# A change to a kernel

A Trainium2 kernel in raw Bass. Each change is traced through the code before it is run; then its result is given, and at the end why.

## The inputs

From the reference program:

~~~python
D_MODEL = 1024
BATCH = 1
SEQ = 512
DEPTH = 2
N_META = 16
ATT_HEAD_DIM = 64
ATT_HEADS = D_MODEL // ATT_HEAD_DIM
ATT_KV_HEADS = ATT_HEADS // 8
ATT_WIDTH = ATT_HEADS * ATT_HEAD_DIM
ATT_KV_WIDTH = ATT_KV_HEADS * ATT_HEAD_DIM
WINDOW = 128
ATT_BLOCK = 128
ROT_DIM = ATT_HEAD_DIM // 4
ROPE_THETA = 500000.0
M_HEADS = 4
M_V_DIM = D_MODEL // M_HEADS
M_QK_DIM = M_V_DIM // 2
M_WIDTH = M_HEADS * M_V_DIM
M_QK_WIDTH = M_HEADS * M_QK_DIM
CHUNK = 64
CONV_K = 4
MIX_WIDTH = ATT_WIDTH + M_WIDTH
SPLIT_SIZES = (ATT_WIDTH, ATT_KV_WIDTH, ATT_KV_WIDTH, ATT_WIDTH,
               M_QK_WIDTH, M_QK_WIDTH, M_WIDTH, M_HEADS, M_HEADS, M_WIDTH, M_WIDTH)
IN_WIDTH = sum(SPLIT_SIZES)
EPS = 1e-6
NEG = -1e30
N_MEM = 256
NEG_INF = -1e30
Q_BLOCK = 128
DIFF_HEADS = 8
DIFF_QK_DIM = 64
DIFF_V_DIM = 2 * DIFF_QK_DIM
DIFF_QK_WIDTH = 2 * DIFF_HEADS * DIFF_QK_DIM
DIFF_WIDTH = DIFF_HEADS * DIFF_V_DIM
DIL_GROUPS = ((128, 1), (512, 4), (2048, 16))
DIL_HEADS = 4
N_BRANCH = 3
def setup_inputs(seed=0):
    out = dict(first_inputs(seed))
    for name, value in second_inputs(seed + 1).items():
        if name != "x":
            out[name + "_2"] = value
    return out
def setup_inputs(seed=0):
    import zlib
    import numpy as np
    out = dict(_drawn_inputs(seed))
    spreads = {}
    factors = {'norm_g': 6.82,
     'attn_q_norm_g': 8.0,
     'attn_k_norm_g': 8.0,
     'attn_sink': 8.0,
     'mlstm_conv_b': 8.0,
     'mlstm_b_i': 177.5,
     'mlstm_out_norm_g': 8.0,
     'g_norm_2': 4.167,
     'diff_lambda_2': 3.033,
     'g_mem_2': 8.0,
     'g_final_2': 22.687}
    for name, (base, spread) in spreads.items():
        noise = np.random.default_rng([zlib.crc32(name.encode()), seed]).standard_normal(out[name].shape)
        drawn = base * np.exp(spread * noise) if base else spread * noise
        out[name] = __import__('jax').numpy.asarray(drawn.astype(out[name].dtype))
    for name, factor in factors.items():
        out[name] = (out[name] * factor).astype(out[name].dtype)
    return out
~~~

## The kernel

This version passes the check below. Parts that the changes do not touch are left out, as marked.

~~~python
from contextlib import ExitStack
import numpy as np
import concourse.bass as bass
from concourse import mybir
F32 = mybir.dt.float32
BF16 = mybir.dt.bfloat16
F32R = mybir.dt.float32r
ALU = mybir.AluOpType
ACT = mybir.ActivationFunctionType
X = mybir.AxisListType.X
L = 528
ZC = 25720
# ... lines 13 to 15 left out
HALF = L // 2
TILES = [(0, 16), (16, 128), (144, 128), (272, 128), (400, 128)]
DIFF_LINE, DIL_LINES = 1024, (384, 256, 256)
LINE = DIFF_LINE + sum(DIL_LINES)
C_ID, C_R, C_BD, C_COS, C_SIN, C_RS, C_J, C_MA, C_MB, C_CT, C_M0, C_W = np.cumsum(
    [0, 128, 128, 128, 528, 528, 528, 128, 272, 144, 128, 128]).tolist()
LAM0 = [0.8 - 0.6 * float(np.exp(-0.3 * l)) for l in range(2)]
QSCALE = float(128 ** -0.5)
# ... lines 24 to 40 left out
class Ins:
# ... lines 42 to 44 left out
    def then_inc(self, name, *keys, by=1):
        self.eng.newest = (name, self.eng.sig.n.get(name, 0) + by)
        self.eng.sig.mark(name, (self.eng.newest, *keys), by)
        self.eng.open = False
        if self.real is not None:
            self.real.then_inc(self.eng.sig.sem[name], by)
        return self
class Eng:
    def __init__(self, e, name, sig):
        self.e, self.name, self.sig = e, name, sig
        self.seen, self.open, self.newest = {}, False, None
    def wait_ge(self, *keys):
        for k in keys:
            if self.e is None:
                self.sig.asked.add(k)
            elif self.sig.at[k] is not None:
                name, v = self.sig.at[k]
                if v > self.seen.get(name, 0):
                    self.e.wait_ge(self.sig.sem[name], v)
                    self.seen[name] = v
    def bar(self, name):
        assert not self.open, (self.name, name, "an increment is missing before the bar")
        self.sig.at["bar", name, self.name] = self.newest
    def matmul(self, o, a, b, start, stop):
        return Ins(self, self.e and self.e.matmul(o, a, b, start=start, stop=stop, skip_group_check=True))
    def transpose(self, o, a, i):
        return Ins(self, self.e and self.e.transpose(o, a, i))
    def activation(self, o, i, f, **kw):
        return Ins(self, self.e and self.e.activation(o, i, f, **kw))
    def tensor_tensor(self, o, a, b, op):
        return Ins(self, self.e and self.e.tensor_tensor(o, a, b, op))
# ... lines 76 to 79 left out
    def scalar_tensor_tensor(self, o, a, s, b, op0, op1):
        return Ins(self, self.e and self.e.scalar_tensor_tensor(out=o, in0=a, scalar=s, in1=b, op0=op0, op1=op1))
# ... lines 82 to 94 left out
    def dma_start(self, o, i):
        return Ins(self, self.e and self.e.dma_start(o, i))
def bars(name):
    return [("bar", name, e) for e in ENGINES]
# ... lines 99 to 108 left out
    return bass.AP(tensor=ap.tensor, offset=ap.offset + 127 * one,
                   ap=[[step, n], [128 * one, cols // 128], [-one, 128]])
# ... lines 111 to 215 left out
class Order:
# ... lines 217 to 219 left out
    def put(self, *step):
        self.o.append(step)
# ... lines 222 to 246 left out
    def proj(self, key, nid, T, u, h, last=None):
# ... lines 248 to 285 left out
    def block1(self, l):
        put, nid = self.put, l
# ... lines 288 to 312 left out
        def fill(s):
            later()
            for kind, a, b in SCHED1[s]:
# ... lines 316 to 330 left out
                self.proj((kind, l, a), nid, L, st["u"], a % 2)
                if kind == "cv":
# ... lines 333 to 344 left out
        if l == 0:
            put("lines")
        u = self.unit(1, l, 0)
        qk(0, u)
        put("vtr", l, g)
# ... lines 350 to 361 stand in the diff
            if 0 <= s - 1 < 32:
                put("sB", l, s - 1)
# ... lines 364 to 368 left out
                put("m_t", l)
            if s == 28:
# ... lines 371 to 387 stand in the diff
                c = h - 1
                u = self.unit(1, l, 4360 + 256 * c)
                for x in range(2):
                    self.proj(("go", l, 2 * c + x), nid, L, u, x)
                    put("goev", l, 2 * c + x)
# ... lines 393 to 396 left out
                for x in range(2):
                    self.proj(("gg", l, 2 * c + x), nid, L, u, x)
                    put("ggev", l, 2 * c + x, self.nsq())
                for j in range(5):
                    if h == 4 and j < 4:
                        put("ys", l, 2 * j)
                        put("ys", l, 2 * j + 1)
                    put("mB", l, c, j, self.nsq())
        put("hsc", l, 3)
        for k in range(8, 14):
            put("ys", l, k)
        if l == 1:
            put("memload", 0)
        add, flush = self.squares(1 + l)
# ... lines 411 to 436 left out
    def block2(self, l):
        put, nid = self.put, 2 + l
# ... lines 439 to 533 left out
        gr = self.gr
# ... lines 535 to 650 left out
def order():
# ... lines 652 to 655 left out
    add, flush = m.squares(0)
# ... lines 657 to 659 left out
    m.put("consts")
# ... lines 661 to 668 left out
def program(nc, I, out):
    with ExitStack() as ctx:
        sig = Signals()
        steps = order()
        def sb(name, cols, dt=F32, p=128):
            return ctx.enter_context(nc.sbuf_tensor(name, [p, cols], dt))
        def k8(ap):
            return ap.rearrange("p (k t) -> p k t", k=8)
        xT, hh, hl = k8(sb("xT", 8 * L)[:, :]), k8(sb("hh", 8 * L, F32R)[:, :]), k8(sb("hl", 8 * L, F32R)[:, :])
        ifh, ifl = sb("ifh", 128, F32R), sb("ifl", 128, F32R)
# ... lines 679 to 685 stand in the diff
        par = sb("par", 512)
        stat = sb("stat", 512)
        with nc.sbuf_tensor("Z", [128, ZC], F32) as Z:
            pass
        ZR = sb("ZR", ZC, F32R)
        NST, NCV = 2, 3
        stg = [sb(f"st{i}", 1024)[:, :] for i in range(NST)]
        cvh = [sb(f"ch{i}", 1024, F32R)[:, :] for i in range(NCV)]
        cvl = [sb(f"cl{i}", 1024, F32R)[:, :] for i in range(NCV)]
# ... lines 695 to 700 stand in the diff
            assert off + cols <= ZC
            return Z[0:p, off:off + cols]
        def zr(off, cols):
# ... lines 704 to 707 left out
        def ps1(key):
            return bank(held_by[key][0])
        def ps2(key):
            return PS[held_by[key][0] // 2][:, :, :]
        def tok(key, T):
            return ps2(key)[:, :, 0:HALF] if T == L else ps1(key)[:, 0:T]
# ... lines 714 to 725 left out
        def mb(c, w, p=128):
            return mskb[0:p, c - C_MA:c - C_MA + w]
# ... lines 728 to 747 left out
        YA1, MQK = k8(z(11040, 4224)), k8(z(15264, 4224))
        YA1r, MQKr = k8(zr(11040, 4224)), k8(zr(15264, 4224))
        MV = z(19488, 5160).rearrange("p (a h d) -> p a h d", a=5, h=4)
# ... lines 751 to 758 left out
        nm, dn, es, rc = (stat[:, 64 * i:64 * i + 64] for i in range(1, 5))
        RQ = stat[:, 320:400].rearrange("p (a h) -> p a h", a=5)
# ... lines 761 to 778 stand in the diff
        def window_parts(dst, src):
            d = windows(dst)
            return [(d[:, :, 0:16], src[:, 0:16].unsqueeze(1).to_broadcast([128, 3, 16])),
                    (d[:, :, 16:144], src[:, 16:400].rearrange("p (w c) -> p w c", w=3)),
                    (d[:, :, 144:272], src[:, 144:528].rearrange("p (w c) -> p w c", w=3))]
        def slot(k):
            return MQK[:, k // 2 + 4 * (k % 2), :]
# ... lines 786 to 840 left out
        def tensor_program(pe):
# ... lines 842 to 847 left out
            def acquire(key, ring, apart=False):
                n = turn_of.get(ring, 0)
                turn_of[ring] = n + 1
                banks = rings[ring][n % len(rings[ring])]
                for b in banks:
                    pe.wait_ge(*held[b])
                    held[b] = [("free", key, b - banks[0])] if apart else [("free", key)]
                held_by[key] = banks
# ... lines 856 to 859 left out
            def xt(k):
                acquire(("xt", k), "PA")
                ps = ps2(("xt", k))
# ... lines 863 to 865 left out
                pe.transpose(ps[:, 1, 0:16], meta[:, 128 * k:128 * k + 128], cst[0:16, C_ID:C_ID + 16]).then_inc(
                    "pe_x", ("full", ("xt", k)))
            def sqp(sid, k, n):
# ... lines 869 to 871 left out
                ps = ps2(key)
# ... lines 873 to 876 left out
            def proj(key, nid, T, u, h, last):
# ... lines 878 to 880 left out
                ps = [ps2(key)[:, j, 0:HALF] for j in range(2)] if T == L else [ps1(key)]
# ... lines 882 to 890 left out
            def proj_t(key, ring, nid, n, xof, u, last):
                acquire(key, ring)
                ps = ps1(key)
# ... lines 894 to 929 left out
            def lines():
                for c in range(0, LINE, 512):
                    key, w = ("line", c), min(512, LINE - c)
                    acquire(key, "BO")
                    pe.wait_ge(("consts",), ("tk",))
                    pe.matmul(ps1(key)[0:20, 0:w], relb, onehot[:, c:c + w], True, True).then_inc(
                        "pe_lines", ("full", key))
            def rope(l, t, n):
                key = ("rope", l, t)
                acquire(key, "P3")
                ps = ps2(key)
# ... lines 941 to 947 left out
            def qkn(l, n):
                t, key = 8, ("qkn", l, 8)
                acquire(("n", key), "P2")
                ps = ps2(("n", key))
# ... lines 952 to 955 left out
            def vtr(l, g):
# ... lines 957 to 965 left out
            def m_s(l):
                key = ("m_s", l)
                acquire(key, "PA")
                ps = ps2(key)
                S0 = ps[0:16, :, 0:128].rearrange("p a (h k) -> p a h k", h=8)
                pe.wait_ge(*[("qm", l, t) for t in range(8)], ("km", l), ("tk",))
# ... lines 972 to 991 left out
            def sA(l, i):
# ... lines 993 to 995 left out
                ps = ps2(key)
                pe.wait_ge(("ql", l, hp), ("kx", l, x), ("tk",))
# ... lines 998 to 1004 left out
            def sB(l, i):
                key, p = ("sB", l, i), Pb[i % 2]
                acquire(key, "P2")
                ps = ps2(key)
                pe.wait_ge(("sp", l, i))
# ... lines 1010 to 1025 left out
            def gr(l, x):
                key = ("gr", l, x)
                acquire(key, "PA")
                ps = ps2(key)
                pe.wait_ge(("hl", l, 7), ("tk",))
                for j in range(2):
                    c = slice(HALF * j, HALF * j + HALF)
                    for k in range(8):
                        o = 64 * l + 8 * k + 4 * x
                        m = mm3(ps[0:4, j, 0:HALF], ifh[:, o:o + 4], ifl[:, o:o + 4], hh[:, k, c], hl[:, k, c],
                                k == 0, k == 7)
                m.then_inc("pe_gates", ("full", key))
            def grt(l):
                key = ("grt", l)
                acquire(key, "BO")
                pe.wait_ge(("g_rb", l), ("g_mr", l))
                for i, (a, n) in enumerate(TILES):
                    pe.transpose(ps1(key)[0:n, 8 * i:8 * i + 4], rb[:, a:a + n], cst[0:4, C_ID:C_ID + 4])
# ... lines 1044 to 1060 stand in the diff
                acquire(key, "BT" if j % 2 else "BO")
# ... lines 1062 to 1068 stand in the diff
                key = ("hn", l, k)
                acquire(key, "P3" if k % 2 else "P2")
                pe.wait_ge(("hsc", l, k // 2))
                for j in range(1, 5):
                    pe.transpose(ps2(key)[:, 0, 128 * j - 128:128 * j], H[:, j, 128 * k:128 * k + 128], idf)
                pe.transpose(ps2(key)[:, 1, 0:16], H[0:16, 0, 128 * k:128 * k + 128],
                             cst[0:16, C_ID:C_ID + 16]).then_inc("pe_hturn", ("full", key))
            def o1(l, n, p, k0, k1):
                key = ("o1", l, n)
                if k0 == 0:
                    acquire(key, "PA")
                ps = ps2(key)
                for k in range(k0, k1):
                    wh, wl = (x[:, k % 8, :] for x in piece8(p[k // 8]))
                    _, yh, yl = y_of(k)
                    pe.wait_ge(("cl", p[k // 8]), ("ys", l, k))
                    for a, b, st, sp_ in ((wh, yh, k == 0, False), (wh, yl, False, False), (wl, yh, False, k == 15)):
                        for j in range(2):
                            m = pe.matmul(ps[:, j, 0:HALF], a, b[:, HALF * j:HALF * j + HALF], st, sp_)
# ... lines 1088 to 1121 left out
            def dA(l, x):
# ... lines 1123 to 1125 left out
                for m_ in range(2):
                    ps, kk = ps2(key)[:, m_, :], KK[h % 3][m_]
                    pe.wait_ge(("dqd", l, h, m_), ("dkl", l, h, m_))
                    pe.matmul(ps, QQ[h % 3][m_][:, c], kk, True, False)
                    pe.matmul(ps, QQl[h % 3][m_][:, c], kk, False, True).then_inc("pe_dscores", ("dA", l, x, m_))
# ... lines 1131 to 1178 left out
            def eT(l, x, q):
                key, (h, g, is_) = ("eT", l, x), DIL_UNITS[x]
                acquire(key, "BT")
                for i, o, c, w, v in dil_blocks(DIL_UNITS[x]):
                    pe.wait_ge(("pn", l, g, i))
# ... lines 1184 to 1247 left out
            do = dict(xt=xt, sqp=sqp, proj=proj, mvmm=mvmm, dvmm=dvmm, lvmm=lvmm, lvpm=lvpm, lines=lines, rope=rope,
                      qkn=qkn, vtr=vtr, m_s=m_s, m_t=m_t, m_o=m_o, sA=sA, sB=sB, sC=sC, gr=gr, grt=grt, mA=mA,
                      mB=mB, hn=hn, o1=o1, memturn=memturn, kvk=kvk, kvv=kvv, dA=dA, dB=dB, dC=dC, oT=oT, lS=lS,
# ... lines 1251 to 1260 left out
        def scalar_program(act):
# ... lines 1262 to 1271 left out
            def nrm0(nid):
# ... lines 1273 to 1275 left out
                act.activation(dd, tok(key, T), ACT.Ln, bias=P("eps")).then_inc("act_norm", ("free", key))
                act.wait_ge(("free", key))
                act.activation(rstd[:, 0:T], rstd[:, 0:T], ACT.Exp, scale=-0.5).then_inc("act_norm", ("rstd", nid))
            def nrm(nid, k, n):
                T = L if nid < 2 else 512
# ... lines 1281 to 1284 left out
            def prep():
                act.wait_ge(("lam0",))
                act.activation(stat[:, 4:8], stat[:, 0:4], ACT.Exp).then_inc("act_prep", ("lam1",))
            def lines():
                for c in range(0, LINE, 512):
                    key, wd = ("line", c), min(512, LINE - c)
                    act.wait_ge(("full", key))
                    act.activation(lsb[:, c:c + wd], ps1(key)[0:20, 0:wd], ACT.Copy).then_inc(
                        "act_lines", ("free", key), ("lsb", c))
            def qkev(l, t, n):
                key, i = ("q", l, t), t % 3
                act.wait_ge(("full", key), *(sqw(n) if t == 8 else []), *bars(("b1", l)))
# ... lines 1297 to 1300 left out
                if t < 8:
                    act.wait_ge(("tk",))
# ... lines 1303 to 1306 left out
            def qkn(l, n):
# ... lines 1308 to 1310 left out
                act.activation(v2(rs), tok(key, L), ACT.Ln, bias=P("eps")).then_inc("act_qkn", ("free", key))
                act.wait_ge(("free", key))
                act.activation(rs, rs, ACT.Exp, scale=-0.5).then_inc("act_qkn", ("rs", l, t))
            def rope(l, t, n):
# ... lines 1315 to 1317 left out
            def swap(l):
                for x in range(2):
                    act.wait_ge(("ks", l, x), *bars(("b1", l)))
# ... lines 1321 to 1327 left out
            def vtr(l, g):
                k0, kb = ("vtr0", l), ("vtr", l)
                act.wait_ge(("full", k0), ("zero", l), *bars(("b1", l)))
# ... lines 1331 to 1336 left out
            def cvev(l, t, g):
                key = ("cv", l, t)
                act.wait_ge(("full", key), *gw(l, g))
# ... lines 1340 to 1346 stand in the diff
                act.activation(sq[n % 2], y, ACT.Tanh).then_inc("act_cv", ("cvt", l, t))
            def mvev(l, c, a):
                key, n = ("mv", l, c, a), TILES[a][1]
                act.wait_ge(("full", key), *bars(("b1", l)))
                act.activation(MV[0:n, a, c, 0:256], ps1(key)[0:n, 0:256], ACT.Copy).then_inc(
# ... lines 1352 to 1356 left out
            def m_s(l):
                act.wait_ge(("m_a", l))
                act.activation(P0, P0, ACT.Exp).then_inc("act_meta", ("m_e", l))
                act.wait_ge(("m_b", l))
                act.activation(e0, e0, ACT.Exp).then_inc("act_meta", ("m_e0", l))
            def sA(l, i):
                key, W = ("sA", l, i), 144 if i % 4 == 0 else 272
                act.wait_ge(("snm", l, i), ("line",), *bars(("b1", l)))
# ... lines 1365 to 1372 left out
                act.activation(es[:, 2 * i:2 * i + 2], es[:, 2 * i:2 * i + 2], ACT.Exp).then_inc(
                    "act_sink", ("see", l, i))
            def sB(l, i):
# ... lines 1376 to 1379 left out
                act.activation(PTM[i % 2][0:80, :], ps2(key)[0:80, 1, 0:256], ACT.Copy)
                act.activation(PTH[i % 2][:, 0:c], ps2(key)[:, 0, 0:c], ACT.Copy).then_inc("act_pt", ("sph", l, i))
            def sC(l, i):
                key, hp, c = ("sC", l, i), i // 4, 16 + 128 * (i % 4)
                kv = slice(64 * (hp // 4), 64 * (hp // 4) + 64)
                act.wait_ge(("full", key), *bars(("b1", l)))
                for j in range(2):
                    m = act.activation(YA1[64 * j:64 * j + 64, hp, c:c + 128], ps1(key)[kv, 128 * j:128 * j + 128],
                                       ACT.Copy)
# ... lines 1389 to 1398 stand in the diff
                act.activation(rb, rb, ACT.Exp, scale=-1.0).then_inc("act_gates", ("g_exp", l))
                act.wait_ge(("g_exp", l))
                act.activation(rb, rb, ACT.Ln, bias=1.0).then_inc("act_gates", ("g_ln", l))
            def grt(l):
# ... lines 1403 to 1417 stand in the diff
                act.activation(sq[n_ % 2][0:n, 0:256], H[0:n, j, 256 * h:256 * h + 256], ACT.Square,
                               accum_out=ssq[0:n, j, h:h + 1]).then_inc("act_mss", ("sqfree", n_), ("mss", l, h, j))
            def goev(l, k):
# ... lines 1421 to 1424 left out
            def ggev(l, k, n):
# ... lines 1426 to 1428 left out
            def ys(l, k):
# ... lines 1430 to 1432 left out
            def memprep(l):
# ... lines 1434 to 1446 left out
            def dqkev(l, t):
# ... lines 1448 to 1493 left out
            def lqev(l, g, x, t):
                if x == 0:
                    key = ("lq", l, g, 0, t)
                    act.wait_ge(("full", key), *(bars(("dend", l)) if g == 0 else [("full", ("lS", l, g - 1, 3))]))
                    act.activation(rev(QG[:, t, :]), perm(tok(key, 512), g) if g else blocks(tok(key, 512)), ACT.Copy,
                                   scale=QSCALE).then_inc(
# ... lines 1500 to 1517 left out
            def lS(l, g, i):
                wd = dil_span(g, i)[1]
# ... lines 1520 to 1527 left out
            def mqev(l, t):
                key = ("mq", l, t)
                act.wait_ge(("full", key), ("yas", l), *(bars(("send", l)) if t < 2 else [("lwts", l)]))
                act.activation(MQ[t], tok(key, 512), ACT.Copy, scale=QSCALE).then_inc(
                    "act_q", ("free", key), ("mq", l, t))
            def lse1(l):
                act.wait_ge(("lsub", l))
                act.activation(LS, LS, ACT.Exp).then_inc("act_lse", ("lex", l))
# ... lines 1536 to 1573 left out
            def fB(l, i):
# ... lines 1575 to 1578 left out
                act.activation(PMT[i % 2][:, 0:512], ps2(key)[:, 0, :], ACT.Copy).then_inc(
# ... lines 1580 to 1605 left out
            def osq(k):
                o, n = ((0, 768), (768, 256))[k]
                act.wait_ge(*[("ot", x) for x in range(8 if k else 6)], ("full", ("fC", 1, 3)))
                for a in range(4):
                    if k or a:
                        act.wait_ge(("osq", k, a - 1) if a else ("osq", 0, 3))
                    act.activation(osq_tmp[:, 0:n], OT2[:, a, o:o + n], ACT.Square,
# ... lines 1613 to 1619 stand in the diff
                      osq=osq, bar=act.bar)
            for kind, *a in steps:
                if kind in do:
                    do[kind](*a)
        def vector_program(dve):
# ... lines 1625 to 1628 left out
            def load():
# ... lines 1630 to 1632 left out
            def xt(k):
                ps = ps2(("xt", k))
                dve.wait_ge(("full", ("xt", k)))
                dve.tensor_copy(xT[:, k, 16:L], ps[:, 0, :])
                dve.tensor_copy(xT[:, k, 0:16], ps[:, 1, 0:16]).then_inc("dve_xt", ("free", ("xt", k)), ("xT", k))
            def nrm(nid, k, n):
                T, g = (L, P(f"g1_{nid}", k)) if nid < 2 else (512, P(f"g2_{nid - 2}", k))
                dve.wait_ge(("rstd", nid), *sqw(n))
# ... lines 1641 to 1646 left out
            def prep():
                dve.wait_ge(("consts",), ("ones",))
# ... lines 1649 to 1670 left out
            def rope(l, t, n):
# ... lines 1672 to 1674 left out
                if t < 8:
                    dve.wait_ge(*bars(("b1", l)))
# ... lines 1677 to 1681 left out
                if t < 8:
                    dve.wait_ge(("qr", l, t), ("line",), *bars(("b1", l)))
# ... lines 1684 to 1687 left out
            def qkn(l, n):
                t, q = 8, QF[2]
                dve.wait_ge(("rs", l, t), ("tk",))
                dve.scalar_tensor_tensor(q, q, P(f"kg_{l}"), RS[t % 3], ALU.mult, ALU.mult).then_inc(
                    "dve_qkn", ("qkn", l, t))
            def swap(l):
                k = QF[2]
                dve.wait_ge(("qr", l, 8), ("line",), *bars(("b1", l)))
# ... lines 1696 to 1707 left out
            def vtr(l, g):
# ... lines 1709 to 1761 left out
            def m_o(l):
                key = ("m_o", l)
                o = ps1(key)[:, 0:256].rearrange("p (a h t) -> p a h t", a=2, h=8)
                dve.wait_ge(("full", key), ("qfree", l, 3), *bars(("b1", l)))
# ... lines 1766 to 1770 left out
            def sA(l, i):
# ... lines 1772 to 1774 left out
                dve.tensor_reduce(nm[:, c], ps2(key)[:, :, 0:W], ALU.max, True).then_inc("dve_smax")
                dve.wait_ge(dve.newest, ("tk",), ("rq", l, hp))
# ... lines 1777 to 1793 left out
                dve.wait_ge(dve.newest, ("zero", l))
# ... lines 1795 to 1797 left out
                dve.tensor_tensor(XMr[p][:, :, 32:48], Pb[p][:, :, 0:16], XM[p][:, :, 0:16], ALU.subtract).then_inc(
                    "dve_smax", ("sp", l, i))
            def sB(l, i):
                key, c = ("sB", l, i), 256 if i % 4 == 0 else 512
                dve.wait_ge(("sph", l, i))
                dve.tensor_tensor(PTL[i % 2][:, 0:c], ps2(key)[:, 0, 0:c], PTH[i % 2][:, 0:c].bitcast(F32),
                                  ALU.subtract).then_inc("dve_pt", ("free", key), ("spt", l, i))
            def grf(l):
                dve.wait_ge(("g_ln", l))
                dve.scalar_tensor_tensor(lf, ra, 0.0, rb, ALU.min, ALU.subtract).then_inc("dve_gates")
                dve.wait_ge(dve.newest, ("g", l, 0))
                dve.tensor_tensor_scan(mr, lf, li, 0.0, ALU.add, ALU.max).then_inc("dve_gates", ("g_mr", l))
                dve.tensor_tensor_scan(ra, cst[0:4, C_RS:C_RS + L], lf, 0.0, ALU.mult, ALU.add).then_inc("dve_gates")
# ... lines 1811 to 1819 stand in the diff
                        "dve_gates", *([("g_rall", l)] if i == 4 else []))
            def grt(l):
                key = ("grt", l)
                dve.wait_ge(("full", key))
                dve.tensor_copy(stat[0:16, 448:456], ps1(key)[0:16, 0:8])
                dve.tensor_copy(stat[:, 456:488], ps1(key)[:, 8:40]).then_inc("dve_gates", ("free", key), ("g_cc", l))
            def ss0(l):
                dve.wait_ge(*bars(("pend", l)))
# ... lines 1828 to 1841 stand in the diff
                dve.wait_ge(("full", key), ("ss0", l))
                dve.tensor_scalar(d, pv[0:n, 256:257], -1.0, None, ALU.mult).then_inc("dve_mB")
# ... lines 1844 to 1849 left out
                dve.wait_ge(dve.newest, *bars(("pend", l)))
                dve.tensor_scalar(H[0:n, j, 256 * h:256 * h + 256], pv[0:n, 0:256], d, None, ALU.mult).then_inc(
                    "dve_mB", ("free", key), ("mh", l, h, j))
            def hsc(l, h):
                dve.wait_ge(("hss", l, h), ("mh", l, h, 4))
                for j, (_, n) in enumerate(TILES):
                    hv = H[0:n, j, 256 * h:256 * h + 256]
                    m = dve.tensor_scalar(hv, hv, ssq[0:n, j, h:h + 1], None, ALU.mult)
                m.then_inc("dve_hsc", ("hsc", l, h))
            def ggev(l, k, n):
# ... lines 1860 to 1866 left out
            def hn(l, k):
# ... lines 1868 to 1870 left out
                dve.scalar_tensor_tensor(y[:, 0:16], ps2(key)[:, 1, 0:16], g, y[:, 0:16], ALU.mult, ALU.mult).then_inc(
                    "dve_hn", ("free", key), ("ym", l, k))
            def ys(l, k):
                y, hi, lo = y_of(k)
                dve.wait_ge(("ysh", l, k))
                dve.tensor_tensor(lo, y, hi.bitcast(F32), ALU.subtract).then_inc("dve_split", ("ys", l, k))
# ... lines 1877 to 1881 left out
            def memprep(l):
# ... lines 1883 to 1903 left out
            def dqkev(l, t):
# ... lines 1905 to 1931 left out
            def dA(l, x):
                key, h, i = ("dA", l, x), x // 4, x % 4
                dve.wait_ge(("gload", l, h))
# ... lines 1935 to 1946 left out
            def dA2(l, x):
# ... lines 1948 to 1950 left out
                dve.wait_ge(dve.newest, ("tk",))
# ... lines 1952 to 1957 left out
            def dnorm(l):
# ... lines 1959 to 2035 left out
            def pn(l, g, i):
                if g < 2:
                    wd, x0 = dil_span(g, i)[1], 16 * g + 4 * i
                    ap = PD[g][:, i, :, 0:wd]
                    dve.wait_ge(("lfw", l))
                    dve.tensor_tensor(ap, ap, grow(fd[:, x0:x0 + 4], wd), ALU.mult).then_inc("dve_pn", ("pn", l, g, i))
# ... lines 2042 to 2088 left out
            def fA(l, i):
                key, c, p = ("fA", l, i), slice(4 * i, 4 * i + 4), PM[i % 2]
                dve.wait_ge(("full", key))
                dve.tensor_reduce(nm_[:, c], ps2(key).rearrange("p a (b k) -> p (a b) k", b=2), ALU.max, True).then_inc(
# ... lines 2093 to 2097 left out
            def fB(l, i):
# ... lines 2099 to 2102 left out
                dve.tensor_copy(PMT[i % 2][:, 512:1024], ps2(key)[:, 1, :]).then_inc(
# ... lines 2104 to 2138 left out
            def final():
# ... lines 2140 to 2145 left out
            do = dict(w=w, load=load, xt=xt, nrm=nrm, prep=prep, rope=rope, qkn=qkn, swap=swap, vtr=vtr, conv=conv, agev=agev,
                      m_s=m_s, m_t=m_t, m_o=m_o, sA=sA, sB=sB, grf=grf, grt=grt, ss0=ss0, mA=mA, mB=mB, hsc=hsc,
                      ggev=ggev, hn=hn, ys=ys, o1ev=o1ev, memprep=memprep, memturn=memturn, kvk=kvk, dqkev=dqkev,
# ... lines 2149 to 2151 left out
                      bar=dve.bar)
# ... lines 2153 to 2155 left out
        def gpsimd_program(pool):
            def nrm(nid, k, n):
                if k % 2:
                    T = L if nid < 2 else 512
# ... lines 2160 to 2162 left out
            def rope(l, t, n):
                pool.wait_ge(("full", ("rope", l, t)), ("qks", l, t) if t < 8 else ("qkn", l, t))
# ... lines 2165 to 2170 left out
            def vtr(l, g):
                pool.wait_ge(("line",), *bars(("b1", l)))
                pool.memset(VS.bitcast(F32), 0.0)
                pool.memset(zr(7040, 512).bitcast(F32), 0.0).then_inc("pool_ones", ("zero", l))
            def mvones(l):
                pool.wait_ge(*bars(("b1", l)))
                pool.memset(MV[:, :, :, 256:258], 1.0).then_inc("pool_ones", ("mvones", l))
            def pn(l, g, i):
                if g == 2:
                    x0, ap = 16 * g + 4 * i, PD[g][:, i, :, 0:128]
                    pool.wait_ge(("lfw", l))
                    pool.tensor_tensor(ap, ap, grow(fd[:, x0:x0 + 4], 128), ALU.mult).then_inc("pool_pn", ("pn", l, g, i))
# ... lines 2183 to 2186 left out
            def dqkev(l, t):
                if t < 8:
                    for e in range(2):
                        (r, other), h, m_ = own(e), 2 * (t % 4) + e, t // 4
                        q, lo = QQ[h % 3][m_], QQl[h % 3][m_]
                        pool.wait_ge(("dqh", l, h, m_))
# ... lines 2193 to 2198 stand in the diff
            def memprep(l):
                pool.wait_ge(("ms0", l))
                rsqrt(sm, 1024, ("memr", l))
            def dnorm(l):
                pool.wait_ge(("dss", l, 31))
                rsqrt(ss, 128, ("dsr", l))
# ... lines 2205 to 2211 stand in the diff
        def sync_program(sp):
            NP = len(stream_plan())
            def piece(r):
                if r < NP:
                    if r >= NST:
                        sp.wait_ge(("cl", r - NST))
                    sp.dma_start(used(r, stg[r % NST]), used(r, I["stream"][r])).then_inc(f"d_st{r % NST}", ("st", r), by=16)
            def w(r):
                piece(r + NST)
            def load():
                sp.dma_start(cst[:, 0:128], I["c_main"][:, 0:128]).then_inc("d_x", by=16)
                sp.dma_start(meta, I["meta"]).then_inc("d_x", by=16)
                for a in range(4):
                    sp.dma_start(xs[:, a, :], I["x"][0, 128 * a:128 * a + 128, :]).then_inc("d_x", by=16)
                sp.dma_start(par[:, 0:n_given], I["params"]).then_inc("d_x", ("x",), by=16)
            def consts():
                for r in range(NST):
                    piece(r)
# ... lines 2230 to 2242 stand in the diff
                    "d_mem", ("mem", l), by=16)
            def bias(off, h, nh, wd):
                return bass.AP(tensor=dline.tensor, offset=h * LINE + off, ap=[[1, 128], [LINE, nh], [1, wd]])
            def gload(l, h):
                if h < 3:
                    sp.wait_ge(("line",), *bars(("b2", l)))
                else:
                    sp.wait_ge(("gtfree", l, h - 3))
                sp.dma_start(GT[h % 3].rearrange("p (a j) -> p a j", a=1), bias(0, h, 1, 896)).then_inc(
                    f"d_gt{h % 3}", ("gload", l, h), by=16)
            def dA(l, x):
                if x % 4 == 3 and x < 20:
                    gload(l, x // 4 + 3)
            def yaspill(l):
                sp.wait_ge(("yar", l))
                for x in range(4):
                    sp.dma_start(ya_dram[l][:, 1024 * x:1024 * x + 1024], z(12288 + 1024 * x, 1024)).then_inc(
                        "d_ya", *([("yas", l)] if x == 3 else []), by=16)
            def dtload(l):
                sp.wait_ge(*bars(("gend", l)))
                l2 = DIFF_LINE + DIL_LINES[0]
                sp.dma_start(DT[:, :, 0:256], bias(DIFF_LINE + 1, 8, 4, 256)).then_inc("d_dt", by=16)
                sp.dma_start(DT[:, :, 256:384], bias(l2 + 1, 12, 4, 128)).then_inc("d_dt", by=16)
                sp.dma_start(DT[:, :, 384:512], bias(l2 + DIL_LINES[1] + 1, 16, 4, 128)).then_inc(
                    "d_dt", ("dt", l), by=16)
            def yaload(l):
                sp.wait_ge(("yas", l), *bars(("eend", l)))
                sp.dma_start(z(14336, 4096), ya_dram[l]).then_inc("d_ya", ("ya2", l), by=16)
            def gbload():
                sp.wait_ge(("full", ("fC", 1, 3)))
                sp.dma_start(gb, I["gf_row"]).then_inc("d_gb", ("gb",), by=16)
            def final():
                for a in range(4):
# ... lines 2276 to 2282 stand in the diff
                    do[kind](*a)
        programs = (("tensor", tensor_program), ("vector", vector_program), ("scalar", scalar_program),
                    ("gpsimd", gpsimd_program), ("sync", sync_program))
        names = dict(tensor="pe", vector="dve", scalar="act", gpsimd="pool", sync="sp")
# ... lines 2287 to 2312 left out
        def put(k0, w, r0, c0):
            k, c = w.shape[0] // 128, v.shape[2]
            v[:, k0:k0 + k, :] = w[:, c0:c0 + c].reshape(k, 128, c).transpose(1, 0, 2)
# ... lines 2316 to 2354 left out
def _consts():
# ... lines 2356 to 2386 left out
    sel = np.zeros((4, 512), f)
# ... lines 2388 to 2410 left out
def kernel(**inputs):
# ... lines 2412 to 2419 left out
    for name, a in small + list(_stream(given).items()) + list(_layout(given).items()) + list(_consts().items()):
        arrays[f"in_{name}_dram"] = a
        aps[name] = nc.dram_tensor(f"in_{name}_dram", a.shape, _mybir.dt.from_np(a.dtype),
                                   kind="ExternalInput").ap()
# ... lines 2424 to 2427 left out
~~~

## The check

Each version is built for the chip and then run in the instruction-level simulator with its race detector on. The run must end, and the outputs must be finite and agree with the reference within bounds. A version can fail by a data race, a semaphore race, a deadlock, NaN or inf, wrong values, a read of memory that it has not written, or a refusal by the build. The simulator fills memory that was never written with NaN and refuses most reads of bytes that still belong to an earlier tile.

## Change 1, to the kernel above

~~~diff
--- before.py
+++ after.py
@@ -350,12 +350,20 @@
         put("swap", l)
         qk(1, u)
         put("mvones", l)
+        put("gr", l, 0)
+        put("gr", l, 1)
         for a in range(3):
             fill(a - 3)
             chain()
         for s in range(35):
             if s < 32:
                 put("sA", l, s)
+            if s == 0:
+                put("gra", l)
+            if s == 2:
+                put("grf", l)
+            if s == 4:
+                put("grt", l)
             fill(s)
             if not any(x[0] == "q" for x in SCHED1[s]):
                 chain()
@@ -371,17 +379,20 @@
                 put("m_o", l)
             later()
         put("bar", ("att", l))
-        put("gr", l, 0)
-        put("gr", l, 1)
-        put("grf", l)
+        for h in range(3):
+            put("decload", l, h)
         fill(35)
         later()
-        put("grt", l)
         put("bar", ("pend", l))
         put("ss0", l)
+        put("dex", l, 0)
         for h in range(5):
             if h < 4:
                 put("mA", l, h)
+            if h < 3:
+                if h == 2:
+                    put("decload", l, 3)
+                put("dex", l, h + 1)
             if h >= 2:
                 put("hsc", l, h - 2)
             if h >= 1:
@@ -679,7 +690,6 @@
         cst = sb("cst", C_MA)
         idb = sb("idb", 128, BF16)
         mskb = sb("mskb", C_W - C_MA, BF16)
-        sel = sb("sel", 512, F32, 4)
         ones = sb("ones", 128)
         rstd = sb("rstd", L)
         sq = [sb(f"sq{i}", L)[:, :] for i in range(2)]
@@ -695,6 +705,7 @@
         PS = [ctx.enter_context(nc.psum_tensor(f"ps{i}", [128, 2, 512], F32)) for i in range(4)]
         dline = nc.dram_tensor("bias_lines", (20, LINE), F32, kind="Internal").ap()
         ya_dram = nc.dram_tensor("ya_spill", (2, 128, 4096), F32, kind="Internal").ap()
+        decay = nc.dram_tensor("decay_rows", (2, 4, 1808), F32, kind="Internal").ap()
         held_by = {}
         halves = [half_piece(r) for r in range(len(stream_plan()))]
         def z(off, cols, p=128):
@@ -761,18 +772,18 @@
         m0, e0, d0 = (stat[0:16, 400 + 16 * i:416 + 16 * i] for i in range(3))
         P0, PT0 = z(10400, 256, 16), z(10656, 256, 16)
         P03 = P0.rearrange("p (h k) -> p h k", h=16)
-        Rall = z(0, 1808, 4)
-        li, lf, mr, ra, rb, zero = [z(1808 + 528 * i, 528, 4) for i in range(6)]
+        li, lf, mr, ra, rb = [z(16848 + 528 * i, 528, 4) for i in range(5)]
+        zero = rstd[0:4, :]
         roff, o = [], 0
         for a, n in TILES:
             roff.append(o - a)
             o += L - a
+        Rall = [li, ra[:, 0:512], z(12096, 384, 4), z(12480, 256, 4), z(12736, 128, 4)]
         CC = stat[:, 448:488].rearrange("p (a h) -> p a h", a=5)
         EM = stat[:, 0:20].rearrange("p (a h) -> p a h", a=5)
         dcol = stat[:, 20:40].rearrange("p (a h) -> p a h", a=5)
         ssq = stat[:, 40:60].rearrange("p (a h) -> p a h", a=5)
-        PSB = [z(1808 + 1808 * i, 1808) for i in range(2)]
-        EB = [z(24650 + 528 * i, 528) for i in range(2)]
+        PSB = [z(1808 * i, 1808) for i in range(3)]
         MPARTS = ((0, 0, 264), (0, 264, 528), (1, 16, 528), (2, 144, 528), (3, 272, 528), (4, 400, 528))
         def windows(ap):
             return ap.rearrange("p (w c) -> p w c", w=3)
@@ -1044,17 +1055,11 @@
                     m = pe.transpose(ps1(key)[0:n, 8 * i + 4:8 * i + 8], mr[:, a:a + n], cst[0:4, C_ID:C_ID + 4])
                 m.then_inc("pe_gates", ("full", key))
             def mA(l, h):
-                pe.wait_ge(("g_rall", l), ("mqk", l, h), ("mqk", l, 4 + h), ("tk",))
+                pe.wait_ge(("mqk", l, h), ("mqk", l, 4 + h), ("tk",))
                 for x, (i, a, b) in enumerate(MPARTS):
-                    key, (o, n), w = ("mA", l, h, x), TILES[i], b - a
-                    acquire(key, "PA")
-                    ps, diag = ps2(key), a == TILES[i][0]
-                    m = pe.matmul(ps[0:n, 0, 0:w], sel[:, 128 * h:128 * h + n], Rall[:, roff[i] + a:roff[i] + b],
-                                  True, not diag)
-                    if diag:
-                        m = pe.matmul(ps[0:n, 0, 0:n], idb[0:n, 0:n], mb(C_CT, n, n), False, True)
-                    m.then_inc("pe_decay", ("mAe", l, h, x))
-                    pe.matmul(ps[0:n, 1, 0:w], MQK[:, 4 + h, o:o + n], MQK[:, h, a:b], True, True).then_inc(
+                    key, (o, n) = ("mA", l, h, x), TILES[i]
+                    acquire(key, "BA")
+                    pe.matmul(ps1(key)[0:n, 0:b - a], MQK[:, 4 + h, o:o + n], MQK[:, h, a:b], True, True).then_inc(
                         "pe_mscores", ("full", key), *([("mAend", l, h)] if x == 5 else []))
             def mB(l, h, j, n_):
                 key, (o, n) = ("mB", l, h, j), TILES[j]
@@ -1062,7 +1067,7 @@
                 pe.wait_ge(("ps", l, h), ("mv", l, h), ("mvones", l))
                 for i in range(j + 1):
                     k = TILES[i][1]
-                    m = pe.matmul(ps1(key)[0:n, 0:258], PSB[h % 2][0:k, roff[i] + o:roff[i] + o + n], MV[0:k, i, h, :],
+                    m = pe.matmul(ps1(key)[0:n, 0:258], PSB[h % 3][0:k, roff[i] + o:roff[i] + o + n], MV[0:k, i, h, :],
                                   i == 0, i == j)
                 m.then_inc("pe_mpv", ("full", key), *([("psbfree", l, h)] if j == 4 else []))
             def hn(l, k):
@@ -1340,7 +1345,7 @@
                 act.activation(v2(G[g % 2]), tok(key, L), ACT.Copy).then_inc("act_cv", ("free", key), ("cvx", l, t))
             def conv(l, t, g, n):
                 y = MQK[:, t, :]
-                act.wait_ge(("cvx", l, t), ("tk",), *bars(("b1", l)))
+                act.wait_ge(("cvx", l, t), ("tk",), *bars(("b1", l)), *([("dec", l), ("full", ("grt", l))] if t > 2 else []))
                 act.activation(y, G[g % 2], ACT.Identity, scale=P(f"cwh_{l}", 24 + t), bias=P(f"cbh_{l}", t)).then_inc(
                     "act_cv", ("cv0", l, t))
                 act.wait_ge(("cv1", l, t), *sqw(n))
@@ -1389,10 +1394,10 @@
                 m.then_inc("act_ya", ("free", key), ("sDe", l, i))
             def gr(l, x):
                 key = ("gr", l, x)
-                act.wait_ge(("full", key), *bars(("att", l)))
+                act.wait_ge(("full", key), *bars(("b1", l)))
                 act.activation(v2((li, ra)[x]), ps2(key)[0:4, :, 0:HALF], ACT.Identity,
                                bias=P(f"{('bi', 'bf')[x]}_{l}", p=4)).then_inc("act_gates", ("free", key), ("g", l, x))
-            def grf(l):
+            def gra(l):
                 act.wait_ge(("g", l, 1))
                 act.activation(rb, ra, ACT.Abs).then_inc("act_gates", ("g_abs", l))
                 act.wait_ge(("g_abs", l))
@@ -1403,15 +1408,11 @@
                 act.wait_ge(("g_cc", l))
                 act.activation(EM[0:16, 0, :], CC[0:16, 0, 4:8], ACT.Exp, scale=-1.0)
                 act.activation(EM[:, 1:5, :], CC[:, 1:5, 4:8], ACT.Exp, scale=-1.0).then_inc("act_gates", ("g_em", l))
-            def mA(l, h):
-                act.wait_ge(("g_cc", l), *bars(("pend", l)))
-                for x, (i, a, b) in enumerate(MPARTS):
-                    e, n, wd = 6 * h + x, TILES[i][1], b - a
-                    act.wait_ge(("mAe", l, h, x))
-                    if e > 1:
-                        act.wait_ge(("efree", l, e - 2))
-                    act.activation(EB[e % 2][0:n, 0:wd], ps2(("mA", l, h, x))[0:n, 0, 0:wd], ACT.Exp,
-                                   bias=CC[0:n, i, h:h + 1]).then_inc("act_decay", ("mAx", l, h, x))
+            def dex(l, h):
+                act.wait_ge(("decm", l, h), ("g_cc", l))
+                for i, (a, n) in enumerate(TILES):
+                    e = PSB[h % 3][0:n, roff[i] + a:roff[i] + L]
+                    act.activation(e, e, ACT.Exp, bias=CC[0:n, i, h:h + 1]).then_inc("act_decay", ("dex", l, h, i))
             def mB(l, h, j, n_):
                 n = TILES[j][1]
                 act.wait_ge(("mh", l, h, j), *sqw(n_))
@@ -1613,7 +1614,7 @@
                                    accum_out=so[:, 4 * k + a:4 * k + a + 1]).then_inc("act_out", ("osq", k, a))
             do = dict(w=w, sqa=sqa, nrm0=nrm0, nrm=nrm, prep=prep, lines=lines, qkev=qkev, qkn=qkn, rope=rope, swap=swap, vev=vev,
                       vtr=vtr, cvev=cvev, conv=conv, mvev=mvev, agev=agev, m_s=m_s, sA=sA, sB=sB, sC=sC, gr=gr,
-                      grf=grf, grt=grt, mA=mA, mB=mB, goev=goev, ggev=ggev, ys=ys, memprep=memprep,
+                      gra=gra, grt=grt, dex=dex, mB=mB, goev=goev, ggev=ggev, ys=ys, memprep=memprep,
                       memturn=memturn, kvvev=kvvev, dqkev=dqkev, dvev=dvev, dgev=dgev, dA=dA, dB=dB, dC=dC,
                       lqev=lqev, lvev=lvev, lvp=lvp, lS=lS, lse0=lse0, mqev=mqev, lse1=lse1, lgev=lgev, eT=eT,
                       eP=eP, yasp=yasp, fA=fA, fB=fB, mgev=mgev, gtev=gtev, ybs=ybs, yms=yms, mgs=mgs, turn=turn,
@@ -1811,9 +1812,9 @@
                 dve.wait_ge(dve.newest)
                 dve.tensor_tensor(rb, li, ra, ALU.subtract).then_inc("dve_gates", ("g_rb", l))
                 dve.memset(zero, 0.0).then_inc("dve_gates")
-                dve.wait_ge(dve.newest, *bars(("att", l)))
+                dve.wait_ge(dve.newest)
                 for i, (a, n) in enumerate(TILES):
-                    rv = Rall[:, roff[i] + a:roff[i] + L]
+                    rv = Rall[i]
                     dve.tensor_tensor_scan(rv, lf[:, a:L], zero[:, 0:L - a], 0.0, ALU.add, ALU.add).then_inc("dve_gates")
                     dve.wait_ge(dve.newest)
                     dve.tensor_tensor(rv, rv, mr[:, a:L], ALU.subtract).then_inc(
@@ -1828,14 +1829,12 @@
                 dve.memset(stat[:, 20:60], 1.0).then_inc("dve_gates", ("ss0", l))
             def mA(l, h):
                 dve.wait_ge(*bars(("pend", l)))
-                if h > 1:
-                    dve.wait_ge(("psbfree", l, h - 2))
                 for x, (i, a, b) in enumerate(MPARTS):
-                    key, n, e = ("mA", l, h, x), TILES[i][1], 6 * h + x
-                    dve.wait_ge(("full", key), ("mAx", l, h, x))
-                    dve.scalar_tensor_tensor(PSB[h % 2][0:n, roff[i] + a:roff[i] + b], ps2(key)[0:n, 1, 0:b - a], QSCALE,
-                                             EB[e % 2][0:n, 0:b - a], ALU.mult, ALU.mult).then_inc(
-                        "dve_mA", ("free", key), ("efree", l, e), *([("ps", l, h)] if x == 5 else []))
+                    key, n = ("mA", l, h, x), TILES[i][1]
+                    e = PSB[h % 3][0:n, roff[i] + a:roff[i] + b]
+                    dve.wait_ge(("full", key), ("dex", l, h, i))
+                    dve.scalar_tensor_tensor(e, ps1(key)[0:n, 0:b - a], QSCALE, e, ALU.mult, ALU.mult).then_inc(
+                        "dve_mA", ("free", key), *([("ps", l, h)] if x == 5 else []))
             def mB(l, h, j, n_):
                 key, n = ("mB", l, h, j), TILES[j][1]
                 d, pv = dcol[0:n, j, h:h + 1], ps1(key)
@@ -2193,6 +2192,12 @@
                         pool.tensor_copy(q[other, :], q[r, :].bitcast(F32))
                         pool.wait_ge(("dql", l, h, m_))
                         pool.tensor_copy(lo[other, :], lo[r, :].bitcast(F32)).then_inc("pool_q", ("dqd", l, h, m_))
+            def dex(l, h):
+                pool.wait_ge(("decl", l, h))
+                for i, (a, n) in enumerate(TILES):
+                    e = PSB[h % 3][0:n, roff[i] + a:roff[i] + a + n]
+                    m = pool.tensor_tensor(e, e, mb(C_CT, n, n), ALU.add)
+                m.then_inc("pool_decay", ("decm", l, h))
             def hsc(l, h):
                 pool.wait_ge(("mss", l, h, 4))
                 rsqrt(ssq[:, :, h], 256, ("hss", l, h))
@@ -2205,7 +2210,7 @@
             def final():
                 pool.wait_ge(("so",))
                 rsqrt(so[:, 8:12], 1024, ("so2",))
-            do = dict(dqkev=dqkev, hsc=hsc, memprep=memprep, dnorm=dnorm, final=final, nrm=nrm, rope=rope, vtr=vtr, mvones=mvones, pn=pn, bar=pool.bar)
+            do = dict(dqkev=dqkev, dex=dex, hsc=hsc, memprep=memprep, dnorm=dnorm, final=final, nrm=nrm, rope=rope, vtr=vtr, mvones=mvones, pn=pn, bar=pool.bar)
             for kind, *a in steps:
                 if kind in do:
                     do[kind](*a)
@@ -2230,13 +2235,21 @@
                 sp.dma_start(ifs, I["w_if"]).then_inc("d_consts", by=16)
                 sp.dma_start(cst[:, 128:C_MA], I["c_main"][:, 128:C_MA]).then_inc("d_consts", by=16)
                 sp.dma_start(masks, I["c_main"][:, C_MA:C_W]).then_inc("d_consts", by=16)
-                sp.dma_start(sel[:, :], I["c_sel"]).then_inc("d_consts", by=16)
                 sp.dma_start(lambdas, I["lambdas"]).then_inc("d_consts", by=16)
                 sp.dma_start(onehot, I["c_onehot"]).then_inc("d_consts", by=16)
                 sp.dma_start(z(6144 + LINE, 20, 32), I["rel_bias_2"]).then_inc("d_consts", ("consts",), by=16)
             def lines():
                 sp.wait_ge(*[("lsb", c) for c in range(0, LINE, 512)])
                 sp.dma_start(dline, lsb).then_inc("d_line", ("line",), by=16)
+            def grf(l):
+                sp.wait_ge(("g_rall", l))
+                for i, (a, n) in enumerate(TILES):
+                    sp.dma_start(decay[l][:, roff[i] + a:roff[i] + L], Rall[i]).then_inc(
+                        "d_dec", *([("dec", l)] if i == 4 else []), by=16)
+            def decload(l, h):
+                sp.wait_ge(("dec", l), *(bars(("att", l)) if h < 3 else [("psbfree", l, 0)]))
+                src = bass.AP(tensor=decay.tensor, offset=(4 * l + h) * 1808, ap=[[0, 128], [1, 1808]])
+                sp.dma_start(PSB[h % 3], src).then_inc(f"d_decl{h % 3}", ("decl", l, h), by=16)
             def memload(l):
                 sp.wait_ge(("full", ("br", 0, 7, 0)) if l else ("psbfree", 1, 3))
                 sp.dma_start(mem_in[l], I["mem_2"][0].rearrange("(a p) d -> p a d", p=128)).then_inc(
@@ -2276,7 +2289,7 @@
                     sp.wait_ge(("fo", a))
                     sp.dma_start(out[0, 128 * a:128 * a + 128, :], OT2[:, a, :]).then_inc("d_out", ("out", a), by=16)
                 sp.wait_ge(("out", 3))
-            do = dict(w=w, load=load, consts=consts, lines=lines, memload=memload, gload=gload,
+            do = dict(w=w, load=load, grf=grf, decload=decload, consts=consts, lines=lines, memload=memload, gload=gload,
                       dA=dA, yaspill=yaspill, dtload=dtload, yaload=yaload, gbload=gbload, final=final)
             for kind, *a in steps:
                 if kind in do:
~~~

### Trace

1. Hunks in order.
- `order`: `gr` moves before the fills. `gra`, `grf`, `grt` move to s = 0, 2, 4. `decload` 0..2 follow bar `att`, and `dex` steps are added around `mA`.
- `sel` goes (512 fp32 on 4 rows, 2 KiB). DRAM `decay_rows` (2, 4, 1808) is new.
- Gate rows `li, lf, mr, ra, rb` move to Z 16848 + 528i. `zero` becomes `rstd[0:4, :]`. `Rall` becomes a list: `li`, `ra[:, 0:512]`, Z 12096, 12480, 12736.
- `PSB` becomes three buffers at 0, 1808, 3616. `EB` goes.
- PE `mA`: decay matmuls go and the ring becomes "BA". `mB` uses `h % 3`.
- ACT: `conv` gains waits for t > 2, `gr` waits `b1`, and `dex` replaces `mA`.
- DVE: the scans write the `Rall` list, and `mA` multiplies in place.
- Pool `dex` adds the mask. SP gains `grf` and `decload`, with semaphores `d_dec` and `d_decl0..2`.

2. Gate row addresses. MQK is at 15264 with 528 columns per slot, so 16848 = 15264 + 3·528. Thus `li`=slot 3, `lf`=4, `mr`=5, `ra`=6, `rb`=7, ending at 19488, where MV starts. The first conv write to slot t is ACT's `activation(y, G[g % 2], ...)`. It waits `("dec", l), ("full", ("grt", l))` exactly for t > 2. The DMAs read `li` and `ra`, the scans read `lf` and `mr` before `g_rall`, and PE's transposes read `rb` and `mr` before `full grt`. All readers are covered.

3. Does the scan overwrite something it needs? `Rall[0]` is `li`. Its last readers are the `mr` scan and `rb = li - ra`, both followed by `dve.wait_ge(dve.newest)`. `Rall[1]` is `ra`, whose last reader is the same subtract. Widths are 528, 512, 384, 256, 128, matching L − a for a = 0, 16, 144, 272, 400. The scans read only `lf[:, a:L]` and `zero`. This closes.

4. `zero` on `rstd`. Pool takes odd k of the norm; may the norm still read `rstd` while DVE clears it? PE `gr` waits `("hl", l, 7)`, which follows the norm's odd pieces on Pool. ACT `gr` waits PE, `gra` waits `g 1`, and DVE `grf` waits `g_ln`. If the hidden norm lines produce hl 7 last, the norm's reads are ordered ahead. The next norm rewrites `rstd` after the layer's outputs, which descend from the scans. No printed step between reads `rstd`.

5. SP `grf`: five DMAs each add 16 on `d_dec`, and `dec` is the fifth mark: 80 for l = 0, 160 for l = 1. The sum is reached only if all five finish, so the Trainium skill's warning on several DMAs sharing one semaphore (the DMA page) does not bite. `decay[l][:, roff[i]+a : roff[i]+L]` gives 0:528, 528:1040, 1040:1424, 1424:1680, 1680:1808, total 1808.

6. `decload`: offset `(4*l+h)*1808`, ap `[[0,128],[1,1808]]` repeats row h on 128 partitions. The largest index is 8·1808, the tensor's end. A repeated source is allowed. h = 0, 1, 2 use separate semaphores, and h = 3 reuses `d_decl0` after waiting `("psbfree", l, 0)`, so the first load is long consumed. `psbfree 0` comes from `mB(l, 0, 4)` in the h = 1 trip, while `decload 3` stands in the h = 2 trip, so no cycle. The layer 1 rewrite of `decay` touches other rows.

7. Who owns Z 0:5424 after `att`? The old code wrote rows there only on partitions 0:4 in 0:4976 after `att`, and PSB only after `pend`. The new loads write 128 partitions before `pend`, while `fill(35)` and `later()` still run. Could a conv or gate temporary live there? Anything spanning 128 partitions within 0:4976 would have collided with the old gate rows. Only 4976:5424 is newly exposed. Buffer definitions are left out, and no printed step of that phase names this range. No fault is shown.

8. `dex` chain. Pool waits `decl` and adds `mb(C_CT, n, n)` in place on the diagonal block, SBUF only, which is legal for it. `mskb` is ready through `tk`, waited by PE `gr` upstream of `dec`. ACT waits `decm` and `g_cc`, then takes exp with bias `CC[0:n, i, h:h+1]`. Tile 0's slice is 0:528 and tile 4's is 1680:1808. ACT also sees `decl` through `decm`. Masked entries become exp(−1e30) = 0. The old form added the same mask by an identity matmul, so values agree.

9. DVE `mA`: it waits the scores and `dex i`, then computes `score·QSCALE·e` with out equal to in1 elementwise. Each bank is released by `("free", key)`. `ps` rises at x = 5 after all parts. `mB` reads PSB[h % 3]. PSB[0] at h = 3 comes from the fresh load. The removed `efree`, `mAx` and `mAe` waits protected only `EB` and the old pair bank. Ring "BA" is not defined in printed lines, so its existence is not shown. Widths of 264 at most fit a bank.

10. Order of the `dex` steps: `dex 0`, mA0, `dex 1`, mA1, `dex 2`, mB0, mA2, `decload 3`, `dex 3`, mB1, mA3. Each wait refers to an earlier step. Could `conv(3)` deadlock? ACT would wait for `dec` while `gra` is behind it only if conv 3 precedes s = 0. SCHED1 is left out. The threshold t > 2 fits conv 3 coming later.

11. `Rall[2..4]` occupy Z 12096:12864, in YA1 slots 2 and 3 (12096:12624, 12624:13152). ACT `sC(l, i)` writes `YA1[..., hp, c:c+128]`. i = 8 gives hp = 2 and c = 16, columns 12112:12240, partitions 0:127, the first four included. Its wait is `("full", key), *bars(("b1", l))`, without `dec`. Is the SP read finished? An earlier ACT wait on `dec` can order it, that is a `conv` with t > 2 before `sC(8)`, around s = 10. The DMAs are issued after s = 2. If conv 3 is filled in by then, ACT's in-order queue closes it. If not, it may be a data race. SCHED1 decides the place of conv 3 and is left out. `m_o` writes the meta columns late, at or after s = 28, when conv is long past 3.

12. DVE's writes to 12096 onward at l = 0 come after the bias-line DMA: DVE has waited `("line",)` in `rope` and `swap` before. ACT `gr` writes MQK slots with `b1`, as early as `conv` already does for the same region.

13. Early EM and CC: stat 0:20 and 448:488 are outside 64:400 and 400:448 used by attention and meta. `ss0` sets 20:60 to 1.0 after `pend`. This closes.

14. Weighing: addresses, widths, DMA counts and the mask close. The riskiest access is the `sC(8)` write over `Rall[2]`, with the schedule hidden. Next is the early PSB load at 4976:5424. Nothing printed fails, so a pass is the forecast, with a data race as the main alternative.

Verdict before the run: it passes the check (chance of passing: 72 in 100).

### Result

The version passed the check.

## Why change 1 passed

A near version failed with a semaphore race:

~~~text
SemaphoreRace: Pool (I-29903) waits for semaphore $223 d_decl >= 16, which can be met by SP (I-30316) (incremented it to 16) and also by SP (I-30318) (incremented it to 48): on hardware the wait may pass after either.
~~~

From that version to this one:

~~~diff
--- before.py
+++ after.py
@@ -2250,5 +2250,5 @@
                 sp.wait_ge(("dec", l), *(bars(("att", l)) if h < 3 else [("psbfree", l, 0)]))
                 src = bass.AP(tensor=decay.tensor, offset=(4 * l + h) * 1808, ap=[[0, 128], [1, 1808]])
-                sp.dma_start(PSB[h % 3], src).then_inc("d_decl", ("decl", l, h), by=16)
+                sp.dma_start(PSB[h % 3], src).then_inc(f"d_decl{h % 3}", ("decl", l, h), by=16)
             def memload(l):
                 sp.wait_ge(("full", ("br", 0, 7, 0)) if l else ("psbfree", 1, 3))
~~~

The easiest place to break was the group of three row loads. `decload` for h = 0, 1, 2 is issued back to back after `put("bar", ("att", l))`, with no wait of one load on another. Pool's `dex` then waits for each load alone.

With `.then_inc("d_decl", ...)`, the marks of h = 0, 1, 2 in layer 0 were 16, 32, 48. The message names Pool waiting for `d_decl >= 16`, met by I-30316 (to 16) or I-30318 (to 48); these are likely the loads of h = 0 and h = 2. The rule comes from the message and the Trainium skill's DMA page: each DMA's increment arrives as separate steps from its engines, so DMAs in flight on one semaphore can fill one another's count.

`f"d_decl{h % 3}"` gives each buffer in flight its own semaphore. h = 3 reuses `d_decl0`, but only after `("psbfree", l, 0)`, so load 0 was waited for and consumed; its marks are 16 and 32, then 48 and 64 in layer 1. `d_dec` is shared by five DMAs but is waited on only at the full sum, 80 and then 160.

The near version was not run on a chip; the skill page describes stale data from this pattern there.

The trace in hindsight. The forecast was right, and step 6 decided it, with the `d_dec` count in step 5.

Step 9 is false: "Widths of 264 at most fit a bank". `MPARTS` holds `(1, 16, 528)`, width 512, which exactly fills a bank of 512 fp32. Step 6's "largest index is 8·1808" is false: it is 7·1808 + 1807 = 14463. Step 10's "only if conv 3 precedes s = 0" is false too: `conv` for t > 2 also waits for `("full", ("grt", l))`, and PE reaches `grt` at s = 4 only after `sB` steps that wait for `("sp", l, i)`, which follow ACT's `sA`. A `conv` 3 in `fill(0)` would hold ACT before `sA` 1 and could deadlock as well.

Step 8 took the mask value, steps 10 and 11 the place of `conv` 3 in `SCHED1`, step 9 the ring "BA" and steps 4 and 7 the norm and temporaries from left-out lines. The pass settles, for the simulator, the doubts on `sC` over `Rall[2]`, on 4976:5424 and on "BA"; why `SCHED1` is safe stays unprinted.

To carry over. When a change prefetches several buffers by DMA and a consumer waits for each one, check that every load in flight has its own semaphore, and that a reused semaphore's earlier load was waited for before the next is issued.
